# A change to a kernel

A Trainium2 kernel in raw Bass. Each change is traced through the code before it is run; then its result is given, and at the end why.

## The inputs

From the reference program:

~~~python
D_MODEL = 1024
BATCH = 1
SEQ = 512
DEPTH = 1
GMLP_WIDTH = 512
GMLP_GROUPS = 4
GMLP_GROUP_DIM = GMLP_WIDTH // GMLP_GROUPS
CHUNK = 128
ATTN_PATTERNS = ((128, 1), (512, 4), (2048, 16))
N_ATTN_GROUPS = len(ATTN_PATTERNS)
HEADS_PER_GROUP = 4
HEAD_DIM = 128
ATTN_GROUP_WIDTH = HEADS_PER_GROUP * HEAD_DIM
ATTN_WIDTH = N_ATTN_GROUPS * ATTN_GROUP_WIDTH
ROPE_DIM = HEAD_DIM // 4
ROPE_THETA = 500000.0
N_BRANCHES = 2
D_FF = 4 * D_MODEL
D_IN = 2 * GMLP_WIDTH + 3 * ATTN_WIDTH + N_BRANCHES * D_MODEL
NORM_EPS = 1e-6
MASK_VALUE = -1e30
DEPTH_2 = 2
CHUNK_2 = 64
N_MIXERS = 4
N_A = len(range(0, DEPTH_2, N_MIXERS))
N_B = len(range(1, DEPTH_2, N_MIXERS))
N_C = len(range(2, DEPTH_2, N_MIXERS))
N_D = len(range(3, DEPTH_2, N_MIXERS))
EPS = 1e-6
Q_BLOCK = 128
MLA_HEADS = 16
MLA_NOPE = 64
MLA_ROPE = 32
MLA_QK = MLA_NOPE + MLA_ROPE
MLA_V = 64
MLA_Q_RANK = 384
MLA_KV_RANK = 256
ROPE_BASE = 10000.0
ML_HEADS = 4
ML_QK = D_MODEL // 8
ML_V = D_MODEL // 4
def setup_inputs(seed=0):
    out = dict(first_inputs(seed))
    for name, value in second_inputs(seed + 1).items():
        if name != "x":
            out[name + "_2"] = value
    return out
def setup_inputs(seed=0):
    import zlib
    import numpy as np
    out = dict(_drawn_inputs(seed))
    spreads = {}
    factors = {'b_gate': 8.0,
     'ln_v_bias': 4.227,
     'norm_mix_2': 4.472,
     'norm_ffn_2': 3.105,
     'mla_q_norm_2': 8.0,
     'mla_kv_norm_2': 8.0,
     'mla_q_gain_2': 8.0,
     'mla_k_gain_2': 8.0,
     'mlstm_head_norm_2': 8.0}
    for name, (base, spread) in spreads.items():
        noise = np.random.default_rng([zlib.crc32(name.encode()), seed]).standard_normal(out[name].shape)
        drawn = base * np.exp(spread * noise) if base else spread * noise
        out[name] = __import__('jax').numpy.asarray(drawn.astype(out[name].dtype))
    for name, factor in factors.items():
        out[name] = (out[name] * factor).astype(out[name].dtype)
    return out
~~~

## The kernel

This version passes the check below. Parts that the changes do not touch are left out, as marked.

~~~python
from contextlib import ExitStack
import concourse.bass as bass
from concourse import mybir
P = 128
S = 512
D = 1024
NT = S // P
KD = D // P
UC = 2048
GW = 512
NG = 3
NH = 4
# ... lines 13 to 18 left out
LH, LQK, LV = 4, 128, 256
CAP = 15.0
EPS = 1e-6
NEG = -1e30
# ... lines 23 to 31 left out
MUL, ADD, SUB, MAXOP, MINOP, BYP = ALU.mult, ALU.add, ALU.subtract, ALU.max, ALU.min, ALU.bypass
class Count:
    def __init__(self, handle):
        self.sem, self.base = handle, 0
    def at(self, n):
        return self.base + n
    def passed(self, n):
        self.base += n
    def copy(self):
        c = Count(self.sem)
        c.base = self.base
        return c
# ... lines 44 to 49 left out
PRODUCTS = {"P1": ("A11", "W", True, 0, 0), "P5": ("S1", "V", True, 1, 1), "P6": ("S2", "W", False, 0, 1),
# ... lines 51 to 59 left out
def plan_units(A):
# ... lines 61 to 63 left out
    def add(groups, *views, side=False, held=0):
        off, pieces, total = 0, [], sum(v.shape[1] * v.shape[2] for v in views)
# ... lines 66 to 71 left out
    at = {}
# ... lines 73 to 97 left out
        at[name] = len(units)
# ... lines 99 to 102 left out
        at[name], chunks[name] = len(units), []
# ... lines 104 to 158 left out
    for _ in range(2):
        add(0, kpn(A["w_in"][0])[:, 0:1, 0:128])
    return units, at, chunks
def build(nc, A, out, stop_after=99):
    with ExitStack() as ctx:
        def sb(name, shape, dt=F32):
            return ctx.enter_context(nc.sbuf_tensor(name, shape, dt))
        def count(name):
            return Count(ctx.enter_context(nc.semaphore(name)))
        units, at, chunks = plan_units(A)
# ... lines 169 to 204 left out
        SCR = sb("scratch", [P, 16384])
        KEYROWS = sb("key_rows", [P, 1024])
        IDENT = sb("ident", [P, P])
        CM = sb("chunk_masks", [P, 2, S])
        MASK = sb("masks", [P, MW], BF16)
        COLS = sb("gain_columns", [P, 10, KD])
        SM = sb("small", [P, 512])
# ... lines 212 to 218 stand in the diff
        MROPES = SM[:, 232:360]
        MGAINS = SM[:, 168:232].rearrange("p (j e) -> p j e", j=2)
        (C_PRE, C_MLP, C_N0, C_F0, C_N1, C_F1, C_HEAD, C_GATE) = range(8)
# ... lines 222 to 235 left out
        ms = count("mean_squares")
        rt = count("roots")
        rs = count("rstd_ready")
        xn = count("normed_tiles")
        tp = count("transposed")
        th = count("T_hi_made")
        tl = count("T_lo_made")
        ev = count("psum_evacuated")
        v1 = count("vector_step")
        resid = count("residual_updated")
        fr = count("relu_made")
        fs = count("square_made")
# ... lines 248 to 252 left out
        sc = count("scores_done")
        smk = count("scores_masked")
        smx = count("score_max_ready")
        pex = count("probs_ready")
        ptr = count("probs_transposed")
        pte = count("probs_T_in_sbuf")
        pvd = count("values_done")
        ond = count("heads_normed")
        rcp = count("denominators_inverted")
        otd = count("heads_transposed")
# ... lines 263 to 286 left out
        drained = count("heads_gated")
        cleared = count("constants_set")
        n_sv = count("norm_squares_beside")
        row_st = count("rows_written_out")
# ... lines 291 to 300 left out
        pre_ld = count("first_gain_rows_landed")
        x1_ld = count("second_tile_landed")
        first_ld = count("first_rows_landed")
# ... lines 304 to 309 stand in the diff
            for off, k, n, view, step in units[u].pieces:
                z = raw(units[u].slot)
                if step == n:
                    slot = z[:, off:off + k * n].rearrange("p (k n) -> p k n", k=k)
                else:
                    slot = z[:, 0:k * step].rearrange("p (k n) -> p k n", k=k)[:, :, off:off + n]
# ... lines 316 to 320 left out
        def split_hi(act, u):
# ... lines 322 to 328 left out
            act.activation(WH[:, u % 2, 0:c], raw(units[u].slot)[:, 0:c], ACT.Copy).then_inc(w_hi, 1)
# ... lines 330 to 336 left out
            def _(sp):
                for u in range(u0, u1):
                    load_unit(sp, u + 2)
        def group_T(pe, u, off, step, kt, bank, srch, srcl, k0=0, width=S, ready=None):
# ... lines 341 to 347 left out
        def group_N(pe, u, off, step, n, kt, out_ap, t, srch, srcl, k0=0, ready=None):
# ... lines 349 to 364 left out
        def norm_halves(which, banks_a, banks_b, part, whole=False, apart=False, behind=False):
            XN = SCR[:, 0:NT * D].rearrange("p (t d) -> p t d", t=NT)
            s0, s1, m0, root, rstd = (SM[:, 432 + i * NT:436 + i * NT] for i in range(5))
# ... lines 368 to 374 left out
            class Steps:
# ... lines 376 to 379 left out
                def last_sum(act, t):
# ... lines 381 to 386 left out
                    act.activation(root[:, t:t + 1], s1[:, t:t + 1], ACT.Sqrt, scale=1.0 / D,
                                   bias=EPSC if whole else m0[:, t:t + 1]).then_inc(rtc.sem, 1)
# ... lines 389 to 464 left out
                def hi_banks(act, h, bs):
                    half = slice(2 * h * P, 2 * h * P + 2 * P)
                    for b in bs:
                        bank = (banks_a, banks_b)[h][b]
# ... lines 469 to 474 left out
                def lo_banks(dve, h, bs):
                    half = slice(2 * h * P, 2 * h * P + 2 * P)
                    for b in bs:
                        bank = (banks_a, banks_b)[h][b]
# ... lines 479 to 506 left out
        def gmlp(block):
            u0 = at["gmlp"]
            ROWS = SCR[:, 16128:16128 + P]
# ... lines 510 to 521 left out
            ve, root, rstd = (SM[:, 80 + 4 * i:84 + 4 * i] for i in range(3))
# ... lines 523 to 558 left out
            def _(pool):
                for t in range(NT):
                    pool.wait_ge(ev.sem, ev.at(t + 1))
                    for c in range(NT):
                        pool.dma_start(VG[t::NT, c, :], VR[32 * c:32 * c + 32, t, :]).then_inc(v_ld.sem, 16)
# ... lines 564 to 726 left out
        def dilated(block, gated, drawn):
            u0 = at["att"]
            gb = groups_total[u0 - 1]
            QK = SCR[:, 0:6144].rearrange("p (b g j s) -> p b g j s", b=2, g=NG, j=2)
            VN = SCR[:, 6144:9216].rearrange("p (b t e) -> p b t e", b=2, t=NT)
            QKW = SCR[:, 0:6144]
            SB = SCR[:, 9216:9728]
            PT = SCR[:, 9728:10240]
# ... lines 735 to 740 left out
            low, den, rden = (SM[:, 36 + 4 * n:40 + 4 * n] for n in range(3))
# ... lines 742 to 744 left out
            NFILL = 10
# ... lines 746 to 765 left out
            tail = []
            @block.sync
            def _(sp):
                sp.dma_start(COS, A["c_cos1"]).then_inc(stage_ld.sem, 16)
                sp.dma_start(SIN, A["c_sin1"]).then_inc(stage_ld.sem, 16)
                for u in range(u0, u0 + 5 * NH + 2):
                    load_unit(sp, u + 2)
            @block.gpsimd
            def _(pool):
                def values_in_row(h):
                    pool.wait_ge(ev.sem, ev.at(NFILL * (h + 1)))
                    if h:
                        pool.wait_ge(pvd.sem, pvd.at(NT * h))
                    for s in range(NT + 1):
                        i0, i1 = max(32 * s - 16, 0), min(32 * s + 16, P)
                        o = 64 if s == 0 else 0
                        pool.dma_start(VS[o:o + NT * (i1 - i0), s, :], VN[i0:i1, h % 2, :, 0:P]).then_inc((nat_v if s < 2 else nat_w).sem, 16)
                pool.wait_ge(gated.sem, gated.at(4))
                pool.memset(VS[0:64, 0, :], 0.0)
                pool.memset(VS[64:P, NT, :], 0.0).then_inc(cleared.sem, 1)
                pool.wait_ge(cleared.sem, cleared.at(1))
                values_in_row(0)
                for h in range(NH):
                    for t in range(NT):
                        pool.wait_ge(ond.sem, ond.at(NT * h + t + 1))
                        pool.dma_start(OS[32 * t:32 * t + 32, 2, :, sent(h)], OS[:, 0, t, sent(h)]).then_inc(nat_o.sem, 16)
                    if h + 1 < NH:
                        values_in_row(h + 1)
# ... lines 794 to 828 left out
                def turn(h, t):
                    i = NT * h + t
                    pe.wait_ge(pex.sem, pex.at(i + 1))
                    if i:
                        pe.wait_ge(pte.sem, pte.at(i))
                    for n2 in range(4):
                        mm = pe.transpose(PS[:, 3, n2 * P:n2 * P + P], SB[:, n2 * P:n2 * P + P], IDENT[:, :])
                    mm.then_inc(ptr.sem, 1)
                def values(h, t):
                    i = NT * h + t
                    if t == 0:
                        pe.wait_ge(ev.sem, ev.at(NFILL * (h + 1)))
                    pe.wait_ge(pte.sem, pte.at(i + 1))
                    if i:
                        pe.wait_ge(ond.sem, ond.at(i))
                    for g in (1, 2):
                        pe.matmul(PS[:, 5, P:2 * P], PT[:, (g + 1) * P:(g + 2) * P], VN[:, h % 2, t, g * P:g * P + P],
                                  start=g == 1, stop=g == 2)
                    if t == 0:
                        pe.wait_ge(nat_v.sem, nat_v.at(16 * 2 * (h + 1)))
                    if t == 1:
                        pe.wait_ge(nat_w.sem, nat_w.at(16 * 3 * (h + 1)))
                    for c in range(2):
                        mm = pe.matmul(PS[:, 5, 0:P], PT[:, c * P:c * P + P], VS[:, t + c, :], start=c == 0, stop=c == 1)
                    mm.then_inc(pvd.sem, 1)
# ... lines 854 to 1038 left out
            def _(sp):
                for u in range(u0 + 2, u0 + 12):
                    load_unit(sp, u + 2)
            @block.tensor
            def _(pe):
                n = 4
                for j in range(2):
                    for q in range(0 if j else 2, 4):
                        u = u0 + 6 * j + q
                        pe.wait_ge(w_lo, u + 1)
                        for c in range(2):
                            if n >= 8:
                                pe.wait_ge(ev.sem, ev.at(n - 8 + 1 if n - 8 < 8 else 8))
                            if n in (16, 20):
                                pe.wait_ge(v1.sem, v1.at(4 if n == 16 else 8))
                            if n == 5:
                                pe.wait_ge(ond.sem, ond.at(0))
                            if n == 6:
                                last_head()
                            if n == 7:
                                pe.wait_ge(attended.sem, attended.at(NH))
                            group_T(pe, u, c * P, 256, KD, n % 8, NTH, NTL)
                            n += 1
                    for b in range(2):
                        u = u0 + 6 * j + 4 + b
                        pe.wait_ge(w_lo, u + 1)
                        if j == 0:
                            pe.wait_ge((gated, attended)[b].sem, (gated.at(4), attended.at(NH))[b])
                        for c in range(4):
                            pe.wait_ge(ev.sem, ev.at(8 * j + 4 * b + c + 1))
                            group_T(pe, u, c * P, 512, 4, n % 8, AH, AL, k0=4 * b)
                            n += 1
            @block.scalar
            def _(act):
                act.wait_ge(ev.sem, ev.at(0))
                for j in range(2):
                    for q in range(4):
                        early = j == 0 and q < 2
                        if j or q == 3:
                            split_hi(act, u0 + 6 * j + q + 1)
                        for c in range(2):
                            n = 16 * j + 2 * q + c
                            act.wait_ge(gemm, gb + n + 1)
                            b, d = q // 2, 2 * (q % 2) + c
                            if j and b:
                                act.wait_ge(v1.sem, v1.at(12))
                            act.activation(SG[:, 2 if b else j, d, :], SG[:, 0, d, :] if early else PS[:, n % 8, :], ACT.Sigmoid,
                                           bias=col(C_GATE + b, 4 * j + d)).then_inc(ev.sem, 1)
                    split_hi(act, u0 + 6 * j + 5)
                    split_hi(act, u0 + 6 * j + 6)
                act.wait_ge(gemm, gb + 24)
                for k in range(KD):
                    act.wait_ge(v1.sem, v1.at(8 + k + 1 if k < 4 else 16 + 2 * (k - 4) + 2))
                    act.activation(NTH[:, k, :], SG[:, k // 4, k % 4, :], ACT.Copy).then_inc(th.sem, 1)
                    if k == KD - 2:
                        split_hi(act, u0 + 13)
# ... lines 1095 to 1140 left out
        def out_product(block, name, gain, banks, nxt, srch, srcl, ready, early, freed, ahead=0):
# ... lines 1142 to 1153 left out
            def _(sp):
                if gain is not None:
                    sp.dma_start(G, gain.to_broadcast([P, D])).then_inc(stage_ld.sem, 16)
                for u in range(u0, u0 + 4):
                    load_unit(sp, u + 2)
# ... lines 1159 to 1382 left out
                def _(pool):
                    pool.wait_ge(stage_ld.sem, stage_in.at(16))
                    for t in (2, 3):
                        pool.wait_ge(acc.sem, acc.at(ended + added[0][t]))
                        pool.tensor_tensor(by_end(TMP, 0, t), acc_half(side(0, t), t), G[:, 512 * side(0, t):512 * side(0, t) + 512], MUL).then_inc(qp.sem, 1)
# ... lines 1388 to 1732 left out
        def mla_down(block, norm, came, banks, banks2):
# ... lines 1734 to 1740 left out
            s0, s1, m0, root, rstd = (SM[:, 472 + 8 * i:480 + 8 * i] for i in range(5))
# ... lines 1742 to 1744 left out
            def _(sp):
                for u in range(u0, u0 + 3):
                    load_unit(sp, u + 2)
            @block.gpsimd
            def _(pool):
                pool.wait_ge(kr_c.sem, kr_c.at(NT))
                pool.wait_ge(tp.sem, tp.at(3))
                for t in range(NT):
                    for c in range(NT):
                        pool.dma_start(KR[t::NT, c, :], KRR[32 * c:32 * c + 32, t, :]).then_inc(kr_ld.sem, 16)
# ... lines 1755 to 1848 left out
        def mla(block, CKV, banks):
            u0 = at["mla"]
            gb = groups_total[u0 - 1]
            NTRI = NT * (NT + 1) // 2
            PT = SCR[:, 0:NTRI * P]
# ... lines 1854 to 1859 left out
            QK = SCR[:, 2688:8832].rearrange("p (b j t h e) -> p b j t h e", b=2, j=2, t=NT, h=4)
            SQ = SCR[:, 8832:10368]
            MV1 = MV + 1
            VN = SCR[:, 10368:10368 + 32 * MV1].rearrange("p (b t h e) -> p b t h e", b=2, t=NT, h=4)
# ... lines 1864 to 1868 left out
            ssum, mean, root, rstd = (SM[:, i * 32:i * 32 + 32] for i in range(4))
            mx = SM[:, 128:132]
            rden = SM[:, 136:144].rearrange("p (b t) -> p b t", b=2)
# ... lines 1872 to 1875 left out
            off = {3: 0, 2: 512, 0: 896, 1: 1024}
            S_AT = {3: (0, 0), 2: (1, 0), 0: (1, 3 * P), 1: (2, 0)}
# ... lines 1878 to 1882 left out
            tail = []
# ... lines 1884 to 1898 left out
            idx = {job: m for m, job in enumerate(order)}
            emptied, turned = [], []
# ... lines 1901 to 1906 left out
            def bank(m):
# ... lines 1908 to 1910 left out
            def _(sp):
                for u in range(u0, u0 + 8):
                    load_unit(sp, u + 2)
            @block.tensor
            def _(pe, ev=ev.copy(), tl=tl.copy(), pex=pex.copy(), a1=a1.copy(), pte=pte.copy(), ond=ond.copy(), fs=fs.copy(), ropes=ropes.copy()):
# ... lines 1916 to 1962 left out
                def turn(n, c):
                    pe.wait_ge(pex.sem, pex.at(4 * n + RAISED[c]))
                    if c == 2:
                        pe.wait_ge(pte.sem, pte.at(2 * n + 1))
                    elif n:
                        pe.wait_ge((pte, a1)[c].sem, (pte.at(2 * n), a1.at(n))[c])
                    for i, (t, j) in enumerate(CHUNKS[c]):
                        mm = pe.transpose(PS[:, 4 if c == 1 else 3, i * P:i * P + P], SB[:, off[t] + j * P:off[t] + j * P + P], IDENT[:, :])
                    mm.then_inc(ptr.sem, 1)
                def values(n):
                    if n:
                        pe.wait_ge(ond.sem, ond.at(n))
                    for t in ORDER:
                        if t == 2:
                            pe.wait_ge(a1.sem, a1.at(n + 1))
                        elif t != 0:
                            pe.wait_ge(pte.sem, pte.at(2 * n + (1 if t == 3 else 2)))
                        for j in range(t + 1):
                            mm = pe.matmul(PS[:, 6, t * MV1:t * MV1 + MV1], PT[:, off[t] + j * P:off[t] + j * P + P],
                                           VN[:, n // 4 % 2, j, n % 4, :], start=j == 0, stop=j == t)
                    mm.then_inc(pvd.sem, 1)
# ... lines 1984 to 2010 left out
            def _(act):
# ... lines 2012 to 2042 left out
                def exps(n):
                    for i, t in enumerate(ORDER):
# ... lines 2045 to 2047 left out
                        act.activation(SB[:, off[t]:off[t] + w], SB[:, off[t]:off[t] + w], ACT.Exp,
                                       bias=nms[:, n % 2, t:t + 1], scale=qs[:, n // 4 % 2, t, n % 4:n % 4 + 1]).then_inc(pex.sem, 1)
# ... lines 2050 to 2106 left out
            def _(pool):
                for g in range(2, 4):
                    pool.wait_ge(xn.sem, xn.at(g + 1))
                    pool.wait_ge(ms.sem, ms.at(3 * g + 1))
                    pool.wait_ge(ev.sem, ev.at(emptied[idx[("kv", g, NT - 1)]]))
                    k = QKB[:, g % 2, 1536:3072]
                    pool.tensor_tensor(SQ, k, k, MUL).then_inc(sq.sem, 1)
            @block.vector
            def _(dve):
# ... lines 2116 to 2159 left out
                def normed(n):
# ... lines 2161 to 2164 left out
                    dve.tensor_tensor(ON[:, :, n % 2 * MV:n % 2 * MV + MV], out[:, :, 0:MV],
                                      rden[:, n % 2, :].unsqueeze(2).to_broadcast([P, NT, MV]), MUL).then_inc(ond.sem, 1)
                def out_lo(pair):
                    m = idx[("out", pair)]
                    dve.wait_ge(ev.sem, ev.at(emptied[m]))
                    dve.tensor_tensor(by_residue(NTL[:, pair, :]), in_order(PS[:, bank(m), :]),
                                      by_residue(NTH[:, pair, :].bitcast(F32)), SUB).then_inc(tl.sem, 1)
                dve.memset(ONES, 1.0).then_inc(cleared.sem, 1)
                split_lo(dve, u0 + 1)
                for k in range(2):
                    dve.wait_ge(th.sem, ckv_hi.at(k + 1))
                    dve.scalar_tensor_tensor(in_place(AL[:, 3 + k, :]), by_tile(PS[:, banks[k], :]), col(C_MISC, 3 + k),
                                             in_place(AH[:, 3 + k, :].bitcast(F32)), MUL, SUB).then_inc(tl.sem, 1)
# ... lines 2178 to 2201 left out
                for n in range(MH):
# ... lines 2203 to 2206 left out
                    dve.wait_ge(ptr.sem, ptr.at(3 * n + 2))
                    if n:
                        dve.wait_ge(pvd.sem, pvd.at(n))
                    dve.tensor_copy(PT[:, 4 * P:8 * P], PS[:, 4, :]).then_inc(a1.sem, 1)
# ... lines 2211 to 2238 left out
            qsc.passed(4); cleared.passed(1)
# ... lines 2240 to 2242 left out
                elif j == 0:
                    pe.wait_ge(made.sem, made.at(MH // 2 - 1))
            return tail, lambda pe, k: pe.wait_ge(made.sem, made.at(k + 1)), freed, (bank(len(order) - 2), bank(len(order) - 1))
# ... lines 2246 to 2267 stand in the diff
            ROWS = (KEYROWS[:, 0:S], KEYROWS[:, S:2 * S], CM[:, 0, :], SCR[:, 15360:15360 + S])
            order = [("f", 0, f) for f in range(4)] + [("v", 0, 0), ("v", 0, 1)] + [("f", 0, f) for f in (4, 5)]
            for h in range(LH):
                more = h + 1 < LH
# ... lines 2272 to 2278 left out
            idx = {job: m for m, job in enumerate(order)}
            bank_of = [2 + job[2] if job[0] == "v" else banks[m] if m < 4 else m % 2 for m, job in enumerate(order[:-2])] + [6, 7]
            emptied = [sum(1 for job in order[:m + 1] if job[0] != "out") for m in range(len(order))]
# ... lines 2282 to 2285 left out
            def _(sp):
                sp.dma_start(WR, A["mlstm_w_if_2"][0].rearrange("(k p) n -> p k n", p=P)).then_inc(stage_ld.sem, 16)
                for c in range(2):
                    sp.dma_start(BI[c], A["mlstm_b_if_2"][0:1, LH * c:LH * c + LH].rearrange("o n -> n o")).then_inc(stage_ld.sem, 16)
                for u in range(u0, u0 + 12):
                    load_unit(sp, u + 2)
# ... lines 2292 to 2303 stand in the diff
                        n = same[-1]
                        if order[n][0] == "out":
                            pe.wait_ge(drained.sem, drained.at(order[n][1] + 1))
                        else:
                            pe.wait_ge(ev.sem, ev.at(emptied[n]))
# ... lines 2309 to 2318 left out
                def job(what):
                    m = idx[what]
                    bank = bank_of[m]
                    freed(m)
                    if what[0] == "f":
# ... lines 2324 to 2326 left out
                        if f // 2 == 1:
                            group_T(pe, u, (f % 2) * KD * P, P, KD, bank, NTH, NTL)
                        else:
                            group_T(pe, u, (f % 2) * P, 256, KD, bank, NTH, NTL)
# ... lines 2331 to 2337 stand in the diff
                                mm = pe.transpose(PS[:, bank, (t % 2) * LV + c * P:(t % 2) * LV + c * P + P],
                                                  VT[:, c, t * P:t * P + P], IDENT[:, :])
                        mm.then_inc(tp.sem, 1)
                    else:
                        k = what[1]
                        pe.wait_ge(xn.sem, xn.at(NT * (k // 2 + 1)))
                        for t in range(NT):
                            mm = pe.transpose(PS[:, bank, t * P:t * P + P], HS[:, k // 2 % 2, t, (k % 2) * P:(k % 2) * P + P], IDENT[:, :])
                        mm.then_inc(otd.sem, 1)
# ... lines 2347 to 2375 stand in the diff
                first_half(1, 0)
                norm.turned(pe, 1)
                pe.wait_ge(w_lo, u0 + 2)
# ... lines 2379 to 2386 left out
                    first_half(f, 1)
                job(("v", 0, 0))
                job(("v", 0, 1))
# ... lines 2390 to 2396 stand in the diff
                pe.wait_ge(v1.sem, v1.at(10))
                for h in range(LH - 1):
# ... lines 2399 to 2405 stand in the diff
                    if h == 0:
                        job(("f", 1, 2))
                    job(("v", h + 1, 0))
# ... lines 2409 to 2412 left out
                    values(h)
                    job(("f", h + 1, 4))
                    job(("f", h + 1, 5))
# ... lines 2416 to 2422 stand in the diff
            def _(act):
                def empty(what):
                    m = idx[what]
                    bank = PS[:, bank_of[m], :]
                    if what[0] == "f":
# ... lines 2428 to 2431 left out
                        if f < 2:
                            act.activation(in_place(VT[:, f, :]), by_tile(bank), ACT.Copy).then_inc(ev.sem, 1)
                        elif f < 4:
                            act.activation(in_place(QK[:, h % 2, f - 2, :]), by_tile(bank), ACT.Copy,
                                           scale=(1.0, float(LQK) ** -0.5)[f - 2]).then_inc(ev.sem, 1)
                        else:
                            act.activation(OGT[:, 2 * h + f - 4, :], bank, ACT.Sigmoid).then_inc(ev.sem, 1)
# ... lines 2439 to 2445 stand in the diff
                split_hi(act, u0 + 1)
                for t in (2, 3):
# ... lines 2448 to 2461 left out
                act.activation(LF, LF, ACT.Exp, scale=-CAP).then_inc(a1.sem, 1)
                act.wait_ge(a1.sem, a1.at(4))
                act.activation(LF, LF, ACT.Ln, bias=1.0).then_inc(a1.sem, 1)
# ... lines 2465 to 2469 left out
                act.wait_ge(gate.sem, gate.at(2))
                act.activation(EM, PS[:, 6, 0:32].rearrange("p (t n) -> p t n", t=NT)[:, :, 4:8], ACT.Exp).then_inc(a1.sem, 1)
# ... lines 2472 to 2494 stand in the diff
                    if more:
                        if h == 0:
# ... lines 2497 to 2504 left out
                    act.wait_ge(ond.sem, ond.at(h + 1))
                    for t in range(NT):
                        if h or t:
                            act.wait_ge(sq.sem, sq.at(4 * h + t))
                        act.activation(JUNK, HS[:, h % 2, t, :], ACT.Square,
                                       accum_out=ssum[:, t:t + 1]).then_inc(sq.sem, 1)
                    act.wait_ge(ms.sem, ms.at(h + 1))
                    act.activation(root, mean, ACT.Sqrt).then_inc(rt.sem, 1)
# ... lines 2513 to 2517 left out
            def _(dve):
                def lo(h, f):
                    split_lo(dve, u0 + 3 * h + f // 2 + 1)
                def drain(k):
                    dve.wait_ge(otd.sem, otd.at(k + 1))
                    dve.scalar_tensor_tensor(by_residue(OT[:, k % 2, :]), in_order(PS[:, bank_of[idx[("out", k)]], :]), col(C_HEAD, k),
                                             by_residue(OGT[:, k, :]), MUL, MUL).then_inc(drained.sem, 1)
                def out_lo(k):
                    dve.wait_ge(th.sem, th.at(k + 1))
                    dve.tensor_tensor(AL[:, k, :], OT[:, k % 2, :], AH[:, k, :].bitcast(F32), SUB).then_inc(tl.sem, 1)
# ... lines 2528 to 2535 left out
                dve.memset(ONE, 1.0).then_inc(c_cast.sem, 1)
                dve.wait_ge(gate.sem, gate.at(1))
                for c, row in enumerate((GI, LF)):
                    dve.tensor_scalar(in_place(row), by_tile(PS[32 * c:32 * c + LH, banks[4], :]), BI[c], None, ADD).then_inc(v1.sem, 1)
                dve.wait_ge(a1.sem, a1.at(2))
                dve.tensor_scalar(GI, GI, CAP, None, MUL).then_inc(v1.sem, 1)
# ... lines 2542 to 2544 left out
                dve.tensor_tensor_scan(NB, ONE, LF, 0.0, MUL, ADD).then_inc(v1.sem, 1)
                dve.wait_ge(v1.sem, v1.at(5))
                dve.tensor_tensor(RA, GI, NB, ADD).then_inc(v1.sem, 1)
                dve.wait_ge(v1.sem, v1.at(6))
                dve.tensor_tensor_scan(RNM, RA, RA, 0.0, MAXOP, MAXOP).then_inc(v1.sem, 1)
                dve.wait_ge(v1.sem, v1.at(7))
                dve.tensor_scalar(RNA, RNM, -1.0, None, MUL).then_inc(v1.sem, 1)
                dve.wait_ge(v1.sem, v1.at(8))
# ... lines 2553 to 2593 stand in the diff
                    if more:
                        lo(h + 1, 2)
                    for i in range(2):
                        if h and more:
# ... lines 2598 to 2606 stand in the diff
                    dve.wait_ge(sq.sem, sq.at(4 * h + 4))
                    dve.tensor_scalar(mean, ssum, 1.0 / LV, EPS, MUL, ADD).then_inc(ms.sem, 1)
                    dve.wait_ge(rt.sem, rt.at(h + 1))
                    dve.reciprocal(rstd, root).then_inc(fr.sem, 1)
                    dve.wait_ge(fr.sem, fr.at(h + 1))
                    for t in range(NT):
                        dve.tensor_scalar(HS[:, h % 2, t, :], HS[:, h % 2, t, :], rstd[:, t:t + 1], None, MUL).then_inc(xn.sem, 1)
                for i in range(2):
                    drain(2 * LH - 2 + i)
                for i in range(2):
                    out_lo(2 * LH - 2 + i)
# ... lines 2618 to 2628 stand in the diff
            return tail, lambda pe, k: pe.wait_ge(made.sem, made.at(k + 1)), freed
        with nc.Block() as block:
            def all_ks(j):
# ... lines 2632 to 2636 left out
            up, dn, turn = bank_sets(banks)
            norm = norm_halves(C_MLP, *turn[0], halves, whole=True)
            early = [(0, range(NT), 0, 4), (1, range(NT), 4, KD)]
# ... lines 2640 to 2645 left out
            up, dn, turn = bank_sets(banks)
            norm = norm_halves(C_F0, *turn[0], halves)
            old = KD - 1
            early = [(0, (0, 1), 0, 4), tail[0:1], (0, (2, 3), 0, 4), tail[1:2], (1, (0, 1), 4, old), tail[2:3], (1, (2, 3), 4, old),
                     (1, range(NT), old, KD)]
            came = out_product(block, "out2", None, banks, norm, NTH, NTL, made, early, freed, ahead=1)
            after = norm_halves(C_N1, *turn[1], by_end)
            came = ffn(block, "ffn2", None, up, dn, norm, came, after, False)
            tail, made, freed = mlstm(block, after, came, (dn[0], dn[1], up[0], up[1], 4))
            banks = ((0, 1, 2, 3), (4, 5, 6, 7))
# ... lines 2656 to 2663 stand in the diff
    import numpy as np
    c = {"c_ident": np.eye(P, dtype=np.float32)}
    i = np.arange(P)[:, None]
    j = np.arange(P)[None, :]
    key = np.arange(2 * P)[None, :] - 64
    apart = key - i
    inside = np.abs(apart) <= RADIUS
    ok = [inside, inside & (key >= 0), inside & (key < P)]
    ok.append(np.abs(j - i) * NT <= RADIUS * DIL[1])
    ok.append((NT * (j - i) % DIL[2] == 0) & (np.abs(j - i) * NT <= RADIUS * DIL[2]))
    c["c_masks"] = np.where(np.concatenate(ok, 1), 0.0, NEG).astype(np.float32)
# ... lines 2675 to 2681 stand in the diff
        e = (e * 2 / np.float32(rotary)) if rotary else e / np.float32(half)
        inv = np.power(np.float64(theta), -e.astype(np.float64)).astype(np.float32)
        return (np.arange(S, dtype=np.float32)[:, None] * inv[None, :]).astype(np.float64)
    a = angles(16, 500000.0, 32)
    a = a.reshape(P, NT, 16).transpose(1, 0, 2).reshape(S, 16)
    cs, sn = np.cos(a).astype(np.float32), np.sin(a).astype(np.float32)
# ... lines 2688 to 2700 left out
def kernel(**inputs):
# ... lines 2702 to 2709 left out
    for name, a in given.items():
        arrays[f"in_{name}_dram"] = a
        views[name] = nc.dram_tensor(f"in_{name}_dram", a.shape, _mybir.dt.from_np(a.dtype), kind="ExternalInput").ap()
    outs = []
    for i, (shape, dtype) in enumerate(_OUTS):
        dt = _mybir.dt.from_np(_np.dtype(dtype))
        outs.append(nc.dram_tensor(f"out_{i}_dram", shape, dt, kind="ExternalOutput").ap())
# ... lines 2717 to 2720 left out
~~~

## The check

Each version is built for the chip and then run in the instruction-level simulator with its race detector on. The run must end, and the outputs must be finite and agree with the reference within bounds. A version can fail by a data race, a semaphore race, a deadlock, NaN or inf, wrong values, a read of memory that it has not written, or a refusal by the build. The simulator fills memory that was never written with NaN and refuses most reads of bytes that still belong to an earlier tile.

## Change 1, to the kernel above

~~~diff
--- before.py
+++ after.py
@@ -212,7 +212,7 @@
         WFH = sb("gate_weights_hi", [P, KD, 36], F32R)
         WFL = sb("gate_weights_lo", [P, KD, 36], F32R)
         EM = SM[:, 400:416].rearrange("p (t h) -> p t h", t=NT)
-        NACOL = SM[:, 416:432].rearrange("p (t h) -> p t h", t=NT)
+        ACOL = SM[:, 416:432].rearrange("p (t h) -> p t h", t=NT)
         PS = ctx.enter_context(nc.psum_tensor("psum", [P, 8, 512], F32))
         EPSC = SM[:, 162:163]
         GC = SM[0:MQK, 160:162]
@@ -304,6 +304,7 @@
         first_hi = count("first_rows_hi")
         first_lo = count("first_rows_lo")
         hsum = count("hidden_sums")
+        ones = count("value_ones_set")
         def raw(slot):
             return RAW[:, slot, :] if slot < 2 else SCR[:, 8192 + UC * (slot - 2):8192 + UC * (slot - 1)]
         def land(sp, u):
@@ -2246,22 +2247,24 @@
         def mlstm(block, norm, came, banks):
             u0 = at["mlstm"]
             gb = groups_total[u0 - 1]
-            NTRI = NT * (NT + 1) // 2
             HS = SCR[:, 0:2048].rearrange("p (b t e) -> p b t e", b=2, t=NT)
             VT = SCR[:, 2048:3072].rearrange("p (c s) -> p c s", c=2)
             OT = SCR[:, 3072:4096].rearrange("p (b s) -> p b s", b=2)
             OGT = SCR[:, 4096:8192].rearrange("p (k s) -> p k s", k=KD)
             QK = SCR[:, 8192:10240].rearrange("p (b j s) -> p b j s", b=2, j=2)
-            VN = SCR[:, 10240:12288].rearrange("p (b t e) -> p b t e", b=2, t=NT)
-            ZB = SCR[:, 12288:13568]
-            PT = SCR[:, 13568:14848]
-            JUNK = SCR[:, 14848:15104]
-            WR = SCR[:, 15104:15168].rearrange("p (k n) -> p k n", k=KD)
-            BI = (SCR[0:LH, 15168:15169], SCR[32:32 + LH, 15168:15169])
-            GI, LF, NB, RA, RNA, RNM, ONE = (SCR[0:LH, 11264 + 512 * i:11776 + 512 * i] for i in range(7))
-            den, dab, dmx, rden, ssum, mean, root, rstd = (SM[:, 200 + 4 * i:204 + 4 * i] for i in range(8))
-            off = [t * (t + 1) // 2 * P for t in range(NT)]
-            S_AT = {3: (2, 0), 2: (3, 0), 0: (3, 3 * P), 1: (4, 0)}
+            VN = SCR[:, 10240:10240 + 8 * (LV + 1)].rearrange("p (b t e) -> p b t e", b=2, t=NT)
+            ZB = SCR[:, 12296:14856].rearrange("p (b w) -> p b w", b=2)
+            JUNK = SCR[:, 14856:15112]
+            WR = SCR[:, 15112:15176].rearrange("p (k n) -> p k n", k=KD)
+            BI = (SCR[0:LH, 15176:15177], SCR[32:32 + LH, 15176:15177])
+            GI, LF, NB, RA, RNA, RNM, ONE = (SCR[0:LH, 11272 + 512 * i:11784 + 512 * i] for i in range(7))
+            DEN = PS[:, 4:8, LV:LV + 1].rearrange("p t e -> p (t e)")
+            dab, dmx, rden, ssum, mean, root, rstd = (SM[:, 200 + 4 * i:204 + 4 * i] for i in range(7))
+            S_AT = {0: (2, 0, 0), 1: (3, 0, 4 * P), 3: (3, 3 * P, 7 * P), 2: (4, 0, 8 * P)}
+            def place(h, j):
+                b, c, o = S_AT[j]
+                w = S - j * P
+                return PS[:, b, c:c + w], ZB[:, h % 2, o:o + w], w
             res_in, added_in = came
             tail = []
             ROWS_OUT = nc.dram_tensor("gate_rows_dram", [LH, S], F32, kind="Internal").ap()
@@ -2292,12 +2295,15 @@
             @block.gpsimd
             def _(pool):
                 pool.wait_ge(v1.sem, v1.at(6))
-                pool.dma_start(ROWS_OUT, RA).then_inc(row_st.sem, 16)
+                pool.memset(VN[:, 0, :, LV:LV + 1], 1.0).then_inc(ones.sem, 1)
+                pool.memset(VN[:, 1, :, LV:LV + 1], 1.0).then_inc(ones.sem, 1)
+                pool.wait_ge(v1.sem, v1.at(8))
+                pool.dma_start(ROWS_OUT, RNA).then_inc(row_st.sem, 16)
                 pool.wait_ge(row_st.sem, row_st.at(16))
                 for h in range(LH):
                     pool.dma_start(ROWS[h], ROWS_OUT[h:h + 1, :].to_broadcast([P, S])).then_inc(row_ld.sem, 16)
             @block.tensor
-            def _(pe, ev=ev.copy(), drained=drained.copy(), xn=xn.copy(), smk=smk.copy(), pte=pte.copy(), rs=rs.copy(), ond=ond.copy()):
+            def _(pe, ev=ev.copy(), drained=drained.copy(), xn=xn.copy(), smk=smk.copy(), ond=ond.copy()):
                 def freed(m):
                     same = [n for n in range(m) if bank_of[n] == bank_of[m]]
                     if same:
@@ -2331,7 +2337,7 @@
                     elif what[0] == "v":
                         h, i = what[1:]
                         if h:
-                            pe.wait_ge((pte, rs)[i].sem, (pte.at(2 * h - 1), rs.at(h))[i])
+                            pe.wait_ge(smk.sem, smk.at(4 * h - 3 + 2 * i))
                         pe.wait_ge(ev.sem, ev.at(emptied[idx[("f", h, 1)]]))
                         for t in (2 * i, 2 * i + 1):
                             for c in range(2):
@@ -2347,29 +2353,22 @@
                 def scores(h):
                     pe.wait_ge(ev.sem, ev.at(emptied[idx[("f", h, 3)]]))
                     if h:
-                        pe.wait_ge(pte.sem, pte.at(2 * h))
-                        pe.wait_ge(rs.sem, rs.at(h))
-                    for t in S_AT:
-                        b, c = S_AT[t]
-                        w = (t + 1) * P
-                        pe.matmul(PS[:, b, c:c + w], QK[:, h % 2, 0, t * P:t * P + P], QK[:, h % 2, 1, 0:w],
+                        pe.wait_ge(smk.sem, smk.at(4 * h))
+                    for j in S_AT:
+                        if h and j == 2:
+                            pe.wait_ge(ond.sem, ond.at(h))
+                        pe.matmul(place(h, j)[0], QK[:, h % 2, 1, j * P:j * P + P], QK[:, h % 2, 0, j * P:S],
                                   start=True, stop=True).then_inc(sc.sem, 1)
-                def turn(h):
+                def values(h):
                     pe.wait_ge(smk.sem, smk.at(4 * h + 4))
-                    for i in range(NTRI):
-                        mm = pe.transpose(PS[:, 2 + i // 4, (i % 4) * P:(i % 4) * P + P], ZB[:, i * P:i * P + P], IDENT[:, :])
-                        if i % 4 == 3 or i == NTRI - 1:
-                            mm.then_inc(ptr.sem, 1)
-                def values(h):
-                    pe.wait_ge(pte.sem, pte.at(2 * h + 2))
-                    pe.wait_ge(rs.sem, rs.at(h + 1))
+                    pe.wait_ge(ones.sem, ones.at(2))
+                    pe.wait_ge(ev.sem, ev.at(emptied[idx[("v", h, 1)]]))
                     if h:
                         pe.wait_ge(ond.sem, ond.at(h))
                     for t in range(NT):
                         for j in range(t + 1):
-                            mm = pe.matmul(PS[:, 6 + t // 2, (t % 2) * LV:(t % 2) * LV + LV],
-                                           PT[:, off[t] + j * P:off[t] + j * P + P], VN[:, h % 2, j, :],
-                                           start=j == 0, stop=j == t)
+                            mm = pe.matmul(PS[:, 4 + t, 0:LV + 1], place(h, j)[1][:, (t - j) * P:(t - j) * P + P],
+                                           VN[:, h % 2, j, :], start=j == 0, stop=j == t)
                     mm.then_inc(pvd.sem, 1)
                 pe.wait_ge(w_lo, u0 + 1)
                 first_half(0, 0)
@@ -2390,7 +2389,7 @@
                 job(("f", 0, 4))
                 pe.wait_ge(v1.sem, v1.at(9))
                 for t in range(NT):
-                    for c, r in ((0, RNA), (4, RNM)):
+                    for c, r in ((0, RA), (4, RNM)):
                         mm = pe.transpose(PS[:, 6, 8 * t + c:8 * t + c + 4], r[:, t * P:t * P + P], IDENT[0:LH, 0:LH])
                 mm.then_inc(gate.sem, 1)
                 job(("f", 0, 5))
@@ -2399,7 +2398,6 @@
                     scores(h)
                     job(("f", h + 1, 0))
                     job(("f", h + 1, 1))
-                    turn(h)
                     for i in range(2):
                         if h:
                             job(("out", 2 * h - 2 + i))
@@ -2416,7 +2414,7 @@
                 job(("out", 2 * LH - 4))
                 scores(LH - 1)
                 job(("out", 2 * LH - 3))
-                tail.extend((lambda: turn(LH - 1), lambda: values(LH - 1)))
+                tail.append(lambda: values(LH - 1))
                 for i in range(2):
                     tail.append(lambda i=i: job(("out", 2 * LH - 2 + i)))
             @block.scalar
@@ -2439,7 +2437,7 @@
                     else:
                         h, i = what[1:]
                         act.wait_ge(tp.sem, tp.at(turned[m]))
-                        act.activation(VN[:, h % 2, 2 * i:2 * i + 2, :], bank.rearrange("p (t e) -> p t e", t=2), ACT.Copy).then_inc(ev.sem, 1)
+                        act.activation(VN[:, h % 2, 2 * i:2 * i + 2, 0:LV], bank.rearrange("p (t e) -> p t e", t=2), ACT.Copy).then_inc(ev.sem, 1)
                 def out_hi(k):
                     act.wait_ge(drained.sem, drained.at(k + 1))
                     act.activation(AH[:, k, :], OT[:, k % 2, :], ACT.Copy).then_inc(th.sem, 1)
@@ -2472,23 +2470,18 @@
                 empty(("f", 0, 5))
                 for h in range(LH):
                     more = h + 1 < LH
-                    for i, t in enumerate(S_AT):
-                        w = (t + 1) * P
+                    for i, j in enumerate(S_AT):
+                        z = place(h, j)[1]
                         act.wait_ge(smx.sem, smx.at(4 * h + i + 1))
-                        act.activation(ZB[:, off[t]:off[t] + w], ZB[:, off[t]:off[t] + w], ACT.Exp,
-                                       bias=NACOL[:, t, h:h + 1]).then_inc(pex.sem, 1)
+                        act.activation(z, z, ACT.Exp, bias=ACOL[:, j, h:h + 1]).then_inc(pex.sem, 1)
                     for f in (0, 1):
                         if more:
                             empty(("f", h + 1, f))
                     if not more:
                         for i in range(2):
                             out_hi(2 * h - 2 + i)
-                    for c in (0, 2):
-                        act.wait_ge(ptr.sem, ptr.at(3 * h + c + 1))
-                        if h and c == 0:
-                            act.wait_ge(pvd.sem, pvd.at(h))
-                        w = min(4 * c + 4, NTRI)
-                        act.activation(PT[:, 4 * c * P:w * P], PS[:, 2 + c, 0:(w - 4 * c) * P], ACT.Copy).then_inc(pte.sem, 1)
+                    if h:
+                        act.wait_ge(pvd.sem, pvd.at(h))
                     for i in range(2):
                         if h and more:
                             out_hi(2 * h - 2 + i)
@@ -2553,41 +2546,27 @@
                 dve.tensor_tensor(RNM, NB, RNA, ADD).then_inc(v1.sem, 1)
                 lo(0, 4)
                 dve.wait_ge(a1.sem, a1.at(6))
-                dve.tensor_copy(NACOL, PS[:, 6, 0:32].rearrange("p (t n) -> p t n", t=NT)[:, :, 0:4]).then_inc(v1.sem, 1)
+                dve.tensor_copy(ACOL, PS[:, 6, 0:32].rearrange("p (t n) -> p t n", t=NT)[:, :, 0:4]).then_inc(v1.sem, 1)
                 for h in range(LH):
                     more = h + 1 < LH
                     if not more:
                         drain(2 * h - 2)
                     dve.wait_ge(row_ld.sem, row_ld.at(16 * LH))
-                    if h:
-                        dve.wait_ge(ptr.sem, ptr.at(3 * h))
-                    for t in S_AT:
-                        w = (t + 1) * P
-                        dve.tensor_tensor(ZB[:, off[t]:off[t] + w], ROWS[h][:, 0:w], CM[:, 1, S - w:S], ADD).then_inc(smx.sem, 1)
+                    for j in S_AT:
+                        _, z, w = place(h, j)
+                        dve.tensor_tensor(z, ROWS[h][:, j * P:S], CM[:, 1, 0:w], ADD).then_inc(smx.sem, 1)
                     if more:
                         lo(h + 1, 0)
                     else:
                         drain(2 * h - 1)
-                    for i, t in enumerate(S_AT):
-                        b, c = S_AT[t]
-                        w = (t + 1) * P
-                        dve.wait_ge(sc.sem, sc.at(4 * h + (1, 3, 4)[b - 2]))
+                    for i, j in enumerate(S_AT):
+                        s, z, w = place(h, j)
+                        dve.wait_ge(sc.sem, sc.at(4 * h + i + 1))
                         dve.wait_ge(pex.sem, pex.at(4 * h + i + 1))
-                        z = ZB[:, off[t]:off[t] + w]
-                        dve.tensor_tensor_reduce(z, PS[:, b, c:c + w], z, 1.0, 0.0, MUL, ADD, den[:, t:t + 1]).then_inc(smk.sem, 1)
-                    dve.wait_ge(smk.sem, smk.at(4 * h + 4))
-                    dve.scalar_tensor_tensor(dab, den, -1.0, den, MUL, MAXOP).then_inc(fs.sem, 1)
-                    dve.wait_ge(fs.sem, fs.at(2 * h + 1))
-                    dve.tensor_tensor(dmx, dab, EM[:, :, h], MAXOP).then_inc(fs.sem, 1)
-                    dve.wait_ge(fs.sem, fs.at(2 * h + 2))
-                    dve.reciprocal(rden, dmx).then_inc(rcp.sem, 1)
+                        dve.tensor_tensor(z, s, z, MUL).then_inc(smk.sem, 1)
                     for i in range(2):
                         if not more:
                             out_lo(2 * h - 2 + i)
-                    dve.wait_ge(ptr.sem, ptr.at(3 * h + 2))
-                    if h:
-                        dve.wait_ge(pvd.sem, pvd.at(h))
-                    dve.tensor_copy(PT[:, 4 * P:8 * P], PS[:, 3, :]).then_inc(rs.sem, 1)
                     for i in range(2):
                         if h and more:
                             drain(2 * h - 2 + i)
@@ -2598,9 +2577,14 @@
                             out_lo(2 * h - 2 + i)
                     if not more:
                         split_lo(dve, u0 + 13)
+                    dve.wait_ge(pvd.sem, pvd.at(h + 1))
+                    dve.scalar_tensor_tensor(dab, DEN, -1.0, EM[:, :, h], MUL, MAXOP).then_inc(fs.sem, 1)
+                    dve.wait_ge(fs.sem, fs.at(2 * h + 1))
+                    dve.tensor_tensor(dmx, DEN, dab, MAXOP).then_inc(fs.sem, 1)
+                    dve.wait_ge(fs.sem, fs.at(2 * h + 2))
+                    dve.reciprocal(rden, dmx).then_inc(rcp.sem, 1)
                     dve.wait_ge(rcp.sem, rcp.at(h + 1))
-                    dve.wait_ge(pvd.sem, pvd.at(h + 1))
-                    dve.tensor_tensor(HS[:, h % 2, :, :], PS[:, 6:8, :].rearrange("p b (t e) -> p (b t) e", t=2),
+                    dve.tensor_tensor(HS[:, h % 2, :, :], PS[:, 4:8, 0:LV],
                                       rden.unsqueeze(2).to_broadcast([P, NT, LV]), MUL).then_inc(ond.sem, 1)
                     if more:
                         lo(h + 1, 4)
@@ -2618,11 +2602,11 @@
             made, drawn = tl.copy(), drained.copy()
             for s in (smk, sc, pex, smx, sq, xn):
                 s.passed(4 * LH)
-            for s in (ond, pvd, rcp, ms, rt, rs, fr):
+            for s in (ond, pvd, rcp, ms, rt, fr):
                 s.passed(LH)
             stage_ld.passed(48); row_st.passed(16); row_ld.passed(16 * LH); a1.passed(6); v1.passed(10); c_cast.passed(1); tp.passed(2 * LH); ev.passed(emptied[-1])
             gate.passed(2); drained.passed(2 * LH); th.passed(2 * LH)
-            otd.passed(2 * LH); tl.passed(2 * LH); ptr.passed(3 * LH); pte.passed(2 * LH); fs.passed(2 * LH)
+            otd.passed(2 * LH); tl.passed(2 * LH); fs.passed(2 * LH); ones.passed(2)
             def freed(pe, j, t):
                 if (j, t) in ((0, 0), (0, 1), (2, 2), (2, 3)):
                     pe.wait_ge(drawn.sem, drawn.at(2 * LH + t - 3))
@@ -2656,8 +2640,8 @@
             up, dn, turn = bank_sets(banks)
             norm = norm_halves(C_F1, *turn[0], halves)
             old = KD - 2
-            early = [(0, (0,), 0, 4), (0, (1,), 0, 2), tail[0:1], (0, (1,), 2, 4), tail[1:2], (0, (2,), 0, 4), (1, (0, 1, 2), 4, old),
-                     tail[2:3], tail[3:4], (0, (3,), 0, 4), (1, (3,), 4, old), (1, range(NT), old, KD)]
+            early = [(0, (0,), 0, 4), tail[0:1], (0, (1,), 0, 4), (0, (2,), 0, 4), (1, (0, 1, 2), 4, old),
+                     tail[1:2], tail[2:3], (0, (3,), 0, 4), (1, (3,), 4, old), (1, range(NT), old, KD)]
             came = out_product(block, "out3", None, banks, norm, AH, AL, made, early, freed, ahead=1)
             ffn(block, "ffn3", None, up, dn, norm, came, None, False, last=True)
 def constants():
@@ -2675,7 +2659,7 @@
     j = np.arange(S)[None, :] - (S - P)
     cm = np.zeros((P, 2, S), np.float32)
     cm[:, 0, :] = np.where((j >= 64) & (i < 64), NEG, 0.0)
-    cm[:, 1, :] = np.where(j > i, NEG, 0.0)
+    cm[:, 1, :] = np.where(i > j + S - P, NEG, 0.0)
     c["c_cm"] = cm
     def angles(half, theta, rotary):
         e = np.arange(half, dtype=np.float32)
~~~

### Trace

1. The hunks, in order.
- NACOL is renamed ACOL, same SM bytes.
- New semaphore `ones`.
- SCR layout: VN widened to 257 columns, ZB doubled to [2, 1280], PT and den removed, DEN in PSUM banks 4..7 column 256, new S_AT and `place`.
- Pool: two memsets of the ones column; ROWS_OUT now from RNA after v1 8.
- PE closure drops pte, rs.
- "v" job waits on smk instead of pte/rs.
- scores transposed (keys on partitions); turn removed; values writes banks 4..7, 257 columns.
- Gate transpose uses RA.
- turn(h) call and tail entry removed.
- ACT writes VN 0:LV; Exp on the new ZB; PT copies replaced by a pvd wait.
- DVE: new mask slice, plain multiply, sc wait becomes i+1, denominators moved after pvd, HS read from banks 4..7.
- passed() counts, `early` tail indices, mask constant.

2. SCR bytes. VN is 10240..12296, ZB 12296..14856, JUNK to 15112, WR to 15176, BI 15176; ROWS[3] starts at 15360. No overlap among these. Gate rows: GI 11272, LF 11784, NB 12296, RA 12808, RNA 13320, RNM 13832, ONE 14344..14856. ZB buffer 0 covers NB, RA and half of RNA. Does the first ZB write overtake their readers? It follows `row_ld.at(16 * LH)`, which follows row_st, so the DMA of RNA has finished. The PE transposes of RA and RNM end at gate 2, then a1 6, which DVE waits on before the ACOL copy. Closed by those two waits.

3. The ones columns. VN[:,1] starts at 11268; its ones lie at 11524, 11781, 12038, 12295, inside GI and LF. GI is last read by v1 increment 6 (RA), LF by increment 5; `pool.wait_ge(v1.sem, v1.at(6))` precedes the memsets. Values waits `ones.at(2)`. ACT writes only 0:LV afterwards. `ones.passed(2)` matches two increments.

4. Score placement, S_AT order j = 0, 1, 3, 2:
- j=0: bank 2, columns 0:512, ZB 0:512, sc 1.
- j=1: bank 3, columns 0:384, ZB 512:896, sc 2.
- j=3: bank 3, columns 384:512, ZB 896:1024, sc 3.
- j=2: bank 4, columns 0:256, ZB 1024:1280, sc 4.
Widths fit; each matmul is at most 512 columns, with start and stop, so cleared bits harm nothing.

5. The DVE read of the scores. The old line waited `sc.at(4 * h + (1, 3, 4)[b - 2])`, that is by bank: both bank 3 matmuls complete before any read of bank 3. The new line waits `sc.at(4 * h + i + 1)`. For h=0, i=1 (j=1): DVE waits sc 2 and pex 2, then reads PS[:, 3, 0:384]. The PE matmul for j=3 writes PS[:, 3, 384:512] and raises sc to 3. Is the read ordered after that write through pex? pex 2 comes from ACT's Exp, which waits smx only; smx comes from DVE's mask additions, which wait on row_ld. Neither chain passes sc 3. ACT's printed waits before the Exp loop concern its own Exp of LF (`a1`) and the gate transposes (`gate` 2), issued on PE before scores(0). Is the write ordered after the read? The matmul for j=3 has no wait (only `h and j == 2` has one), and smk is waited only at the top of scores. So a VectorE read and a TensorE write of bank 3, all 128 partitions, are unordered. The Trainium skill, PSUM — Partial Sum Buffer, states that two engines on one bank and quadrant collide even at disjoint columns, and that guarding must be by bank. One more path: `lo(h + 1, 0)` precedes the multiplies and calls split_lo, whose waits are left out; they are not relied on. For h=3 there is no lo: `drain(5)` waits otd 6, raised by `job(("out", 2 * LH - 3))`, which PE issues after scores(3); matmuls complete in order, so h=3 is ordered. For h=0..2 no printed line orders the pair. This is a bank conflict.

6. Bank 4 reuse. scores(h) j=2 waits `ond.at(h)`, after DVE's reads of DEN and HS of head h-1. values(h) waits smk 4h+4, after DVE read bank 4 scores. For h=0 bank 4 held the gate result (banks[4]=4), read at v1 2..3, and PE waits v1 10. Ordered.

7. Banks 2 and 3 for "v" jobs. Job ("v", h, 0) waits smk 4h-3: for h=1 that is 1, the read of bank 2. Job ("v", h, 1) waits 4h-1 = 3, both reads of bank 3. Correct. scores(h) overwriting banks 2, 3 needs the "v" banks emptied: values(h-1) waits only ("v", h-1, 1), while scores(h) waits emptied of ("f", h, 3); the rest of `order` is left out, so this is left open.

8. values writes banks 4..7. Bank 5 is new: bank_of uses banks[0..3] for the first four jobs, emptied before values(0) waits ev for ("v", 0, 1). Bank 6 gate columns: ACOL copy is v1 10, waited by PE; EM read ends at a1 6, before it. Each tile t has its own bank and group, start at j=0. The last "out" jobs use banks 6, 7 after `xn.at(16)`, which follows HS. In the tail, values(3) writes banks 4, 5 while out3 runs; out3's bank use is left out.

9. ZB double buffer. DVE writes ZB[h%2] at head h; the last reader was values(h-2). DVE waited `pvd.at(h)` in head h-1 before its denominators, so values(h-1) is done. Closed by that wait. VN: ACT waits `pvd.at(h)` before emptying head h+1's values; correct for buffer (h+1)%2.

10. Values. Exponent at key k, query q: RNA[q] + RA[k] + mask; before it was RA[key] + RNA[query], the same. Mask: j = col - 384, so j + S - P = col; NEG where partition > col, key after query in the diagonal block; slice 0:w starts at that block. lhsT block (t-j) of key tile j gives queries of tile t. dab = max(-DEN, EM), dmx = max(DEN, dab) = max(|den|, EM). Each instruction has one PSUM input. DEN's rearrange merges a size-1 dimension. SM slices 200..228 fit. fs counts 2 per head, as passed.

11. Among the removed waits: ptr 3h before the ZB write (replaced, step 9), pte and rs (replaced, steps 6, 7). The tail has three entries; `early` uses 0:1, 1:2, 2:3. No wait asks for a count that is never raised.

12. Weighing. Arithmetic and counts hold. The one fault shown by printed lines is step 5: DVE's read of bank 3 after sc 2 against PE's write that raises sc 3, unordered from head 0 unless the unseen split_lo waits cover it. It comes before the open points of steps 7 and 8. The forecast is a data race, as a PSUM bank conflict.

Verdict before the run: it fails with a data race (chance of passing: 27 in 100).

### Result

The version failed with a data race.

~~~text
PsumBankConflict: PSUM bank conflict (core 0): DVE READ(psum) and the earlier PE WRITE(psum) both use PSUM bank 3, partitions 0-31, and nothing orders them: the earlier instruction is PE instruction #6837 and engine DVE is only synchronized with PE instructions through #6836.
Prior Instruction I-12715 :  PE Matmult out=[dt.float32@psum_set+1920:[[4096, 128], [1, 128]]] in=[dt.float32@scratch_set+8576:[[16384, 128], [1, 128]], dt.float32@scratch_set+9088:[[16384, 128], [1, 128]]] start_tensor_calc=True stop_tensor_calc=True tile_size=(128, 128) tile_position=(0, 0)  update:S[scores_done]++1
Current Instruction I-13618 : DVE TensorTensor wait:S[probs_ready]>=82 out=[dt.float32@scratch_set+12808:[[16384, 128], [1, 384]]] in=[dt.float32@psum_set+1536:[[4096, 128], [1, 384]], dt.float32@scratch_set+12808:[[16384, 128], [1, 384]]] op=AluOpType.mult  update:S[scores_masked]++1
~~~

## Trying a fix

Step 5 of the trace found this. The DVE multiply waits for `probs_ready` 82, writes scratch column 12808 and reads PSUM column 1536, so it is j=1 of head 0. PE's write at 1920 is j=3, in bank 3 too, and raises `sc` to 3.

~~~diff
--- before.py
+++ after.py
@@ -2562,5 +2562,5 @@
                     for i, j in enumerate(S_AT):
                         s, z, w = place(h, j)
-                        dve.wait_ge(sc.sem, sc.at(4 * h + i + 1))
+                        dve.wait_ge(sc.sem, sc.at(4 * h + (1, 3, 3, 4)[i]))
                         dve.wait_ge(pex.sem, pex.at(4 * h + i + 1))
                         dve.tensor_tensor(z, s, z, MUL).then_inc(smk.sem, 1)
~~~

The read of j=1 now waits for both bank 3 matmuls of its head, and j=3 keeps its count of 3. The matmul of j=3 waits for nothing that this read raises, so the higher count cannot deadlock. Later writes to bank 3 wait for both reads through `smk`. What remains is a second fault hidden behind this one: the reuse of banks in the tail or the shifted scratch layout, where lines are left out. The printed waits cover those cases. Chance of passing: 84 in 100.

The patched version deadlocked.

~~~text
DeadlockException: Deadlock detected!
simulate(): machine quiescent with 17 timeline(s) still parked — deadlock:
  core 0 I-13545: parked on SemWait { wait: SyncWait { sync_type: semaphore, id: 138, ant_name: Some("heads_normed"), wait_mode: sem_ge_imm, wait_value: Some(36), wait_reg: None }, receive_overhead_ns: 4 }
  core 0 I-13770: parked on SemWait { wait: SyncWait { sync_type: semaphore, id: 137, ant_name: Some("values_done"), wait_mode: sem_ge_imm, wait_value: Some(36), wait_reg: None }, receive_overhead_ns: 7 }
  core 0 I-13772: parked on DeviceAcquire { device: Engine { engine: DVE, component: WAIT_STAGE }, role: OTHER, parts: DeviceParts { mask: 65535, mode: 0 } }
  core 0 I-13774: parked on DeviceAcquire { device: Engine { engine: DVE, component: WAIT_STAGE }, role: OTHER, parts: DeviceParts { mask: 65535, mode: 0 } }
[cut]
~~~

### A second try, on top of the first

The first fault is gone and a second shows. The message, which is cut, parks one timeline on `heads_normed` 36 and one on `values_done` 36. `LH` is 4, so these are ACT's wait for `ond` and DVE's wait for `pvd` in the last head. Both need `values(3)`, which runs from `tail`, after `mlstm` has ended. Its new line `pe.wait_ge(ones.sem, ones.at(2))` reads `ones` only then. By that time `ones.passed(2)` has moved the base from 0 to 2, so PE waits for 4, while the two memsets raise only 2. The PE wait itself is not in the printed part. A repair can keep the base of the block, as the header does with copies of `ev`, `smk` and `ond`. `drained` and `xn` are copied too, so `ones` is the only one missing.

~~~diff
--- before.py
+++ after.py
@@ -2304,5 +2304,5 @@
                     pool.dma_start(ROWS[h], ROWS_OUT[h:h + 1, :].to_broadcast([P, S])).then_inc(row_ld.sem, 16)
             @block.tensor
-            def _(pe, ev=ev.copy(), drained=drained.copy(), xn=xn.copy(), smk=smk.copy(), ond=ond.copy()):
+            def _(pe, ev=ev.copy(), drained=drained.copy(), xn=xn.copy(), smk=smk.copy(), ond=ond.copy(), ones=ones.copy()):
                 def freed(m):
                     same = [n for n in range(m) if bank_of[n] == bank_of[m]]
~~~

With the copy, `ones.at(2)` is 2 in the block and in the tail, and the two memsets reach it. `values(3)` can then raise `pvd` to 36, after which DVE raises `ond`. The other waits of the tail already use copies. The remaining risk lies behind this stop: the banks 4 to 7 that `values(3)` writes are reused by the output product, in lines left out, though the later `out` jobs wait for `xn` first. Chance of passing: 90 in 100.

The patched version passed the check.

The check passes with both patches in, so no race and no deadlock is left in the simulator; the patched version was not run on a chip. Together they cure the two faults. Only the overlap of the j=1 read with the j=3 matmul is given up, and the bank rule forbids that. The copy of `ones` was not run without the other patch. The banks of the output product in the tail rested on left-out lines. The first try's sentence "The printed waits cover those cases." is false for the tail: the printed wait on `ones` itself deadlocked there.

## Why change 1 failed

The rule comes from the message and from the Trainium skill, PSUM — Partial Sum Buffer: two engines on one bank and quadrant collide even at disjoint columns. The original kernel also shared bank 3, protected by `(1, 3, 4)[b - 2]`, which waited for the last matmul of the bank.

The second fault has its own rule: a closure that runs from `tail` evaluates `at()` after `passed()`, so a count that it waits on and whose base has moved by then comes out wrong, unless the closure holds a copy or `at()` is counted from the base after `passed()`. Before the change, `values` waited on `pte`, `rs` and `ond`, all copied in the PE header.

On a chip, an overlap in time of the read and the write can raise `PSUM_COLLISION` and give wrong reads (not run).

The trace in hindsight. The forecast was right. Step 5 decided it, naming the reported pair; the message settles its doubt about the left-out `split_lo` waits, which do not order this pair.

Step 11 is false: "No wait asks for a count that is never raised." The tail's `values(LH - 1)` asks for `ones` 4, against 2 increments, and the first try's run deadlocked on it. Step 3 counted the increments but missed this. Step 12 is false for the same reason where it says that the counts hold and that step 5 is the one fault shown by printed lines.

Steps 7 and 8 rested on left-out lines; the passing run flags no race there, in the simulator only.

To carry over. When score tiles are re-placed in PSUM or their wait is rewritten, list which matmuls share a bank and quadrant, and check that each read there by another engine is ordered, before or after, with every write there, not only with the write of its own columns. When a new counter is waited on in a deferred `tail` call, evaluate `at()` with the base it has after `passed()`, unless the closure holds its own copy.
